# Down projection of the feed-forward block: where the Strassen-style weight sums S1 and S2 live, the DVE order around them, and when the first weight quarter may be reloaded

A Trainium2 kernel in raw Bass, reviewed for correctness before it was run.

## The reference

~~~python
import math
import jax, jax.numpy as jnp
from jax import lax
import numpy as np
D_MODEL = 1024
BATCH = 1
SEQ = 512
DEPTH = 2
DEC_BATCH = 8
DEC_SEQ = 1
PAST_LEN = 4096
PAGE_SIZE = 128
N_MIXERS = 2
N_ML = (DEPTH + 1) // 2
N_GD = DEPTH // 2
N_MEM = 256
D_FF = 2816
FFN_RES = 0.5
EPS = 1e-6
ML_HEADS = 4
ML_DV = D_MODEL // ML_HEADS
ML_DQK = ML_DV // 2
ML_CHUNK = 64
ML_PROJ = 2 * ML_HEADS * ML_DQK + 2 * D_MODEL + 2 * ML_HEADS
GD_HEADS = 8
GD_DK = 128
GD_DV = D_MODEL // GD_HEADS
GD_CONV = 4
GD_CHUNK = 64
GD_QKV = 2 * GD_HEADS * GD_DK + GD_HEADS * GD_DV
GD_PROJ = GD_QKV + GD_HEADS * GD_DV + 2 * GD_HEADS
XA_HEADS = 4
XA_DH = D_MODEL // XA_HEADS
kernel_name = 'hybrid_mlstm_gdn_macaron_memory_step'
def rms_norm(x, g):
    xf = x.astype(jnp.float32)
    y = xf * lax.rsqrt(jnp.mean(xf * xf, axis=-1, keepdims=True) + EPS)
    return (y * g.astype(jnp.float32)).astype(x.dtype)
def head_rms(x, g):
    y = x * lax.rsqrt(jnp.mean(x * x, axis=-1, keepdims=True) + EPS)
    return y * g.astype(jnp.float32)
def l2_normalize(x):
    return x * lax.rsqrt(jnp.sum(x * x, axis=-1, keepdims=True) + EPS)
def swiglu(h, w_gate, w_up, w_down):
    return (jax.nn.silu(h @ w_gate) * (h @ w_up)) @ w_down
def pad_time(a, pad, value):
    if pad == 0:
        return a
    widths = [(0, 0)] * a.ndim
    widths[1] = (0, pad)
    return jnp.pad(a, widths, constant_values=value)
def chunk_layout(length, chunk):
    c = min(chunk, length)
    n_chunks = -(-length // c)
    return c, n_chunks, n_chunks * c - length
def to_chunks(a, n_chunks, c):
    b = a.shape[0]
    return jnp.moveaxis(a.reshape((b, n_chunks, c) + a.shape[2:]), 1, 0)
def from_chunks(a, length):
    n_chunks, b, c = a.shape[:3]
    return jnp.moveaxis(a, 0, 1).reshape((b, n_chunks * c) + a.shape[3:])[:, :length]
def mlstm_chunked(q, k, v, i_pre, log_f, C0, n0, m0):
    length = q.shape[1]
    c, n_chunks, pad = chunk_layout(length, ML_CHUNK)
    xs = (pad_time(q, pad, 0.0), pad_time(k, pad, 0.0), pad_time(v, pad, 0.0),
          pad_time(i_pre, pad, -jnp.inf), pad_time(log_f, pad, 0.0))
    xs = tuple(to_chunks(a, n_chunks, c) for a in xs)
    incl = jnp.tril(jnp.ones((c, c), dtype=bool))
    def step(carry, inp):
        C, nv, m = carry
        qc, kc, vc, ic, fc = [jnp.moveaxis(a, 2, 1) for a in inp]
        b = jnp.cumsum(fc, axis=-1)
        a_inter = b + m[..., None]
        dmat = jnp.where(incl, b[..., :, None] - b[..., None, :] + ic[..., None, :], -jnp.inf)
        m_t = jnp.maximum(a_inter, jnp.max(dmat, axis=-1))
        w_inter = jnp.exp(a_inter - m_t)
        s_qk = jnp.einsum('bhtd,bhsd->bhts', qc, kc) * jnp.exp(dmat - m_t[..., None])
        num = w_inter[..., None] * jnp.einsum('bhtd,bhde->bhte', qc, C) + jnp.einsum('bhts,bhse->bhte', s_qk, vc)
        den = w_inter * jnp.einsum('bhtd,bhd->bht', qc, nv) + jnp.sum(s_qk, axis=-1)
        h = num / jnp.maximum(jnp.abs(den), jnp.exp(-m_t))[..., None]
        m_new = m_t[..., -1]
        w_k = jnp.exp(b[..., -1:] - b + ic - m_new[..., None])
        carry_decay = jnp.exp(b[..., -1] + m - m_new)
        C_new = carry_decay[..., None, None] * C + jnp.einsum('bhs,bhsd,bhse->bhde', w_k, kc, vc)
        n_new = carry_decay[..., None] * nv + jnp.einsum('bhs,bhsd->bhd', w_k, kc)
        return (C_new, n_new, m_new), jnp.moveaxis(h, 1, 2)
    (C, nv, m), hs = lax.scan(step, (C0, n0, m0), xs)
    return from_chunks(hs, length), C, nv, m
def gdn_chunked(q, k, v, beta, log_g, S0):
    length = q.shape[1]
    c, n_chunks, pad = chunk_layout(length, GD_CHUNK)
    xs = tuple(to_chunks(pad_time(a, pad, 0.0), n_chunks, c) for a in (q, k, v, beta, log_g))
    incl = jnp.tril(jnp.ones((c, c), dtype=bool))
    strict = jnp.tril(jnp.ones((c, c), dtype=bool), -1)
    eye = jnp.eye(c, dtype=jnp.float32)
    def step(S, inp):
        qc, kc, vc, bc, gc = [jnp.moveaxis(a, 2, 1) for a in inp]
        gam = jnp.cumsum(gc, axis=-1)
        decay = jnp.exp(jnp.where(incl, gam[..., :, None] - gam[..., None, :], -jnp.inf))
        kk = jnp.einsum('bhtd,bhsd->bhts', kc, kc)
        a_mat = jnp.where(strict, bc[..., :, None] * kk * decay, 0.0) + eye
        u = lax.linalg.triangular_solve(a_mat, bc[..., None] * vc, left_side=True, lower=True, unit_diagonal=True)
        w = lax.linalg.triangular_solve(a_mat, (bc * jnp.exp(gam))[..., None] * kc,
                                        left_side=True, lower=True, unit_diagonal=True)
        u = u - jnp.einsum('bhtd,bhde->bhte', w, S)
        qk = jnp.einsum('bhtd,bhsd->bhts', qc, kc) * decay
        o = jnp.einsum('bhtd,bhde->bhte', qc * jnp.exp(gam)[..., None], S) + jnp.einsum('bhts,bhse->bhte', qk, u)
        g_last = gam[..., -1]
        k_dec = kc * jnp.exp(g_last[..., None] - gam)[..., None]
        S_new = jnp.exp(g_last)[..., None, None] * S + jnp.einsum('bhsd,bhse->bhde', k_dec, u)
        return S_new, jnp.moveaxis(o, 1, 2)
    S, os_ = lax.scan(step, S0, xs)
    return from_chunks(os_, length), S
def mlstm_mixer(h, w_in, b_i, b_f, g_head, w_out, C0, n0, m0):
    bsz, length, _ = h.shape
    f32 = jnp.float32
    hq = ML_HEADS * ML_DQK
    p = h @ w_in
    q, k, v, o, ig, fg = jnp.split(
        p, [hq, 2 * hq, 2 * hq + D_MODEL, 2 * hq + 2 * D_MODEL, 2 * hq + 2 * D_MODEL + ML_HEADS], axis=-1)
    q = q.astype(f32).reshape(bsz, length, ML_HEADS, ML_DQK)
    k = k.astype(f32).reshape(bsz, length, ML_HEADS, ML_DQK) * ML_DQK ** -0.5
    v = v.astype(f32).reshape(bsz, length, ML_HEADS, ML_DV)
    i_pre = ig.astype(f32) + b_i.astype(f32)
    log_f = jax.nn.log_sigmoid(fg.astype(f32) + b_f.astype(f32))
    hh, C, n, m = mlstm_chunked(q, k, v, i_pre, log_f, C0.astype(f32), n0.astype(f32), m0.astype(f32))
    hh = head_rms(hh, g_head.reshape(ML_HEADS, ML_DV)).reshape(bsz, length, D_MODEL)
    out = (hh * jax.nn.sigmoid(o.astype(f32))).astype(h.dtype)
    return out @ w_out, C, n, m
def gdn_mixer(h, conv_prev, w_in, conv_w, a_log, dt_bias, g_out, w_out, S0):
    bsz, length, _ = h.shape
    f32 = jnp.float32
    p = h @ w_in
    qkv, z, b_pre, a_pre = jnp.split(p, [GD_QKV, GD_QKV + D_MODEL, GD_QKV + D_MODEL + GD_HEADS], axis=-1)
    ext = jnp.concatenate([conv_prev.astype(qkv.dtype), qkv], axis=1)
    conv = ext[:, 0:length] * conv_w[0]
    for j in range(1, GD_CONV):
        conv = conv + ext[:, j:j + length] * conv_w[j]
    conv = jax.nn.silu(conv).astype(f32)
    new_conv = ext[:, length:]
    q, k, v = jnp.split(conv, [GD_HEADS * GD_DK, 2 * GD_HEADS * GD_DK], axis=-1)
    q = l2_normalize(q.reshape(bsz, length, GD_HEADS, GD_DK)) * GD_DK ** -0.5
    k = l2_normalize(k.reshape(bsz, length, GD_HEADS, GD_DK))
    v = v.reshape(bsz, length, GD_HEADS, GD_DV)
    beta = jax.nn.sigmoid(b_pre.astype(f32))
    log_g = -jnp.exp(a_log.astype(f32)) * jax.nn.softplus(a_pre.astype(f32) + dt_bias.astype(f32))
    o, S = gdn_chunked(q, k, v, beta, log_g, S0.astype(f32))
    o = head_rms(o, g_out) * jax.nn.silu(z.astype(f32).reshape(bsz, length, GD_HEADS, GD_DV))
    return o.reshape(bsz, length, D_MODEL).astype(h.dtype) @ w_out, S, new_conv
def mem_kv(mem, g_mem, w_k, w_v):
    bsz = mem.shape[0]
    m = rms_norm(mem, g_mem)
    k = (m @ w_k).reshape(bsz, N_MEM, XA_HEADS, XA_DH)
    v = (m @ w_v).reshape(bsz, N_MEM, XA_HEADS, XA_DH)
    return k, v
def cross_attend(h, k, v, w_q, w_o):
    bsz, length, _ = h.shape
    q = (h @ w_q).reshape(bsz, length, XA_HEADS, XA_DH)
    s = jnp.einsum('blhd,bmhd->bhlm', q, k.astype(q.dtype)).astype(jnp.float32) * XA_DH ** -0.5
    p = jax.nn.softmax(s, axis=-1).astype(h.dtype)
    o = jnp.einsum('bhlm,bmhd->blhd', p, v.astype(h.dtype)).reshape(bsz, length, D_MODEL)
    return o @ w_o
def _trunk(x, mem_k, mem_v, ml_C, ml_n, ml_m, gd_S, gd_conv, P):
    new_C, new_n, new_m, new_S, new_conv = [], [], [], [], []
    for layer in range(DEPTH):
        j = layer // N_MIXERS
        x = x + FFN_RES * swiglu(rms_norm(x, P['g_ffn1'][layer]), P['ffn1_w_gate'][layer],
                                 P['ffn1_w_up'][layer], P['ffn1_w_down'][layer])
        h = rms_norm(x, P['g_mix'][layer])
        if layer % N_MIXERS == 0:
            y, C, n, m = mlstm_mixer(h, P['ml_w_in'][j], P['ml_b_i'][j], P['ml_b_f'][j], P['ml_g_head'][j],
                                     P['ml_w_out'][j], ml_C[j], ml_n[j], ml_m[j])
            new_C.append(C)
            new_n.append(n)
            new_m.append(m)
        else:
            y, S, cv = gdn_mixer(h, gd_conv[j], P['gd_w_in'][j], P['gd_conv_w'][j], P['gd_a_log'][j],
                                 P['gd_dt_bias'][j], P['gd_g_out'][j], P['gd_w_out'][j], gd_S[j])
            new_S.append(S)
            new_conv.append(cv)
        x = x + y
        x = x + cross_attend(rms_norm(x, P['g_xattn'][layer]), mem_k[layer], mem_v[layer],
                             P['xa_w_q'][layer], P['xa_w_o'][layer])
        x = x + FFN_RES * swiglu(rms_norm(x, P['g_ffn2'][layer]), P['ffn2_w_gate'][layer],
                                 P['ffn2_w_up'][layer], P['ffn2_w_down'][layer])
    y = rms_norm(x, P['g_final'])
    return y, jnp.stack(new_C), jnp.stack(new_n), jnp.stack(new_m), jnp.stack(new_S), jnp.stack(new_conv)
def setup_inputs(seed: int = 0) -> dict:
    key = jax.random.key(seed)
    ks = iter(jax.random.split(key, 48))
    def nrm(shape, scale):
        return jax.random.normal(next(ks), shape, jnp.float32) * scale
    def unif(shape, lo, hi):
        return jax.random.uniform(next(ks), shape, jnp.float32, lo, hi)
    def gain(shape):
        return 1.0 + nrm(shape, 0.02)
    D = D_MODEL
    s_d = D ** -0.5
    s_ff = D_FF ** -0.5
    dt = jnp.exp(unif((N_GD, GD_HEADS), math.log(1e-3), math.log(1e-1)))
    return {
        'x_prompt': nrm((BATCH, SEQ, D), 1.0),
        'x_sample': nrm((DEC_BATCH, DEC_SEQ, D), 1.0),
        'mem_prompt': nrm((BATCH, N_MEM, D), 1.0),
        'cache_mem_k': nrm((DEPTH, DEC_BATCH, N_MEM, XA_HEADS, XA_DH), 1.0),
        'cache_mem_v': nrm((DEPTH, DEC_BATCH, N_MEM, XA_HEADS, XA_DH), 1.0),
        'state_mlstm_C': nrm((N_ML, DEC_BATCH, ML_HEADS, ML_DQK, ML_DV), 0.1),
        'state_mlstm_n': nrm((N_ML, DEC_BATCH, ML_HEADS, ML_DQK), 0.1),
        'state_mlstm_m': nrm((N_ML, DEC_BATCH, ML_HEADS), 1.0),
        'state_gdn_S': nrm((N_GD, DEC_BATCH, GD_HEADS, GD_DK, GD_DV), 0.1),
        'state_gdn_conv': nrm((N_GD, DEC_BATCH, GD_CONV - 1, GD_QKV), 1.0),
        'g_ffn1': gain((DEPTH, D)),
        'ffn1_w_gate': nrm((DEPTH, D, D_FF), s_d),
        'ffn1_w_up': nrm((DEPTH, D, D_FF), s_d),
        'ffn1_w_down': nrm((DEPTH, D_FF, D), s_ff),
        'g_mix': gain((DEPTH, D)),
        'ml_w_in': nrm((N_ML, D, ML_PROJ), s_d),
        'ml_b_i': -2.0 + nrm((N_ML, ML_HEADS), 0.1),
        'ml_b_f': unif((N_ML, ML_HEADS), 3.0, 6.0),
        'ml_g_head': gain((N_ML, ML_HEADS * ML_DV)),
        'ml_w_out': nrm((N_ML, D, D), s_d),
        'gd_w_in': nrm((N_GD, D, GD_PROJ), s_d),
        'gd_conv_w': nrm((N_GD, GD_CONV, GD_QKV), GD_CONV ** -0.5),
        'gd_a_log': jnp.log(unif((N_GD, GD_HEADS), 1.0, 16.0)),
        'gd_dt_bias': dt + jnp.log(-jnp.expm1(-dt)),
        'gd_g_out': gain((N_GD, GD_DV)),
        'gd_w_out': nrm((N_GD, D, D), s_d),
        'g_xattn': gain((DEPTH, D)),
        'g_mem': gain((DEPTH, D)),
        'xa_w_q': nrm((DEPTH, D, D), s_d),
        'xa_w_k': nrm((DEPTH, D, D), s_d),
        'xa_w_v': nrm((DEPTH, D, D), s_d),
        'xa_w_o': nrm((DEPTH, D, D), s_d),
        'g_ffn2': gain((DEPTH, D)),
        'ffn2_w_gate': nrm((DEPTH, D, D_FF), s_d),
        'ffn2_w_up': nrm((DEPTH, D, D_FF), s_d),
        'ffn2_w_down': nrm((DEPTH, D_FF, D), s_ff),
        'g_final': gain((D,)),
    }
def reference(x_prompt, x_sample, mem_prompt, cache_mem_k, cache_mem_v, state_mlstm_C, state_mlstm_n,
              state_mlstm_m, state_gdn_S, state_gdn_conv, g_ffn1, ffn1_w_gate, ffn1_w_up, ffn1_w_down, g_mix,
              ml_w_in, ml_b_i, ml_b_f, ml_g_head, ml_w_out, gd_w_in, gd_conv_w, gd_a_log, gd_dt_bias, gd_g_out,
              gd_w_out, g_xattn, g_mem, xa_w_q, xa_w_k, xa_w_v, xa_w_o, g_ffn2, ffn2_w_gate, ffn2_w_up,
              ffn2_w_down, g_final):
    P = {
        'g_ffn1': g_ffn1, 'ffn1_w_gate': ffn1_w_gate, 'ffn1_w_up': ffn1_w_up, 'ffn1_w_down': ffn1_w_down,
        'g_mix': g_mix,
        'ml_w_in': ml_w_in, 'ml_b_i': ml_b_i, 'ml_b_f': ml_b_f, 'ml_g_head': ml_g_head, 'ml_w_out': ml_w_out,
        'gd_w_in': gd_w_in, 'gd_conv_w': gd_conv_w, 'gd_a_log': gd_a_log, 'gd_dt_bias': gd_dt_bias,
        'gd_g_out': gd_g_out, 'gd_w_out': gd_w_out,
        'g_xattn': g_xattn, 'xa_w_q': xa_w_q, 'xa_w_o': xa_w_o,
        'g_ffn2': g_ffn2, 'ffn2_w_gate': ffn2_w_gate, 'ffn2_w_up': ffn2_w_up, 'ffn2_w_down': ffn2_w_down,
        'g_final': g_final,
    }
    f32 = jnp.float32
    mks, mvs = [], []
    for layer in range(DEPTH):
        k, v = mem_kv(mem_prompt, g_mem[layer], xa_w_k[layer], xa_w_v[layer])
        mks.append(k)
        mvs.append(v)
    prompt_mem_k = jnp.stack(mks)
    prompt_mem_v = jnp.stack(mvs)
    zC = jnp.zeros((N_ML, BATCH, ML_HEADS, ML_DQK, ML_DV), f32)
    zn = jnp.zeros((N_ML, BATCH, ML_HEADS, ML_DQK), f32)
    zm = jnp.zeros((N_ML, BATCH, ML_HEADS), f32)
    zS = jnp.zeros((N_GD, BATCH, GD_HEADS, GD_DK, GD_DV), f32)
    zconv = jnp.zeros((N_GD, BATCH, GD_CONV - 1, GD_QKV), x_prompt.dtype)
    y_prompt, p_C, p_n, p_m, p_S, p_conv = _trunk(x_prompt, prompt_mem_k, prompt_mem_v, zC, zn, zm, zS, zconv, P)
    y_sample, s_C, s_n, s_m, s_S, s_conv = _trunk(x_sample, cache_mem_k, cache_mem_v, state_mlstm_C, state_mlstm_n,
                                                  state_mlstm_m, state_gdn_S, state_gdn_conv, P)
    return (y_prompt, y_sample, prompt_mem_k, prompt_mem_v, p_C, p_n, p_m, p_S, p_conv, s_C, s_n, s_m, s_S, s_conv)
_drawn_inputs = setup_inputs
def setup_inputs(seed=0):
    import zlib
    import numpy as np
    out = dict(_drawn_inputs(seed))
    spreads = {}
    factors = {'ml_g_head': 3.755,
     'gd_g_out': 24.777,
     'g_xattn': 8.0,
     'g_mem': 2.82,
     'g_ffn2': 4.733,
     'g_final': 7.184}
    for name, (base, spread) in spreads.items():
        noise = np.random.default_rng([zlib.crc32(name.encode()), seed]).standard_normal(out[name].shape)
        drawn = base * np.exp(spread * noise) if base else spread * noise
        out[name] = __import__('jax').numpy.asarray(drawn.astype(out[name].dtype))
    for name, factor in factors.items():
        out[name] = (out[name] * factor).astype(out[name].dtype)
    return out
~~~

## The kernel before

This version passed the check below.

Parts that the change does not touch are left out, as marked.

~~~python
from contextlib import ExitStack, contextmanager
import concourse.bass as bass
from concourse import mybir
ALU = mybir.AluOpType
ACT = mybir.ActivationFunctionType
AX = mybir.AxisListType
F32 = mybir.dt.float32
F32R = mybir.dt.float32r
BF16 = mybir.dt.bfloat16
P = 128
D = 1024
KC = D // P
LP = 512
NS = 8
T = LP + NS
TH = T // 2
FF = 2816
FC = FF // P
FH = FC // 2
SQ = 5
NTG = 5
TG = T // NTG
NMEM = 256
MT = NMEM // P
XH = 4
XD = D // XH
MLH = 4
MLQ = 512
GH = 8
EPS = 1e-6
TB = LP // P
BIG = 1e30
# ... lines 33 to 61 left out
def program(nc, a, o):
    with ExitStack() as ctx:
        def sb(name, shape, dt=F32):
            return ctx.enter_context(nc.sbuf_tensor(name, shape, dt))
        def sem(name):
            return ctx.enter_context(nc.semaphore(name))
# ... lines 68 to 77 left out
        R = sb("R", [P, T])
# ... lines 79 to 101 left out
        ctx.enter_context(nc.sbuf_tensor("region", [P, room // 4], F32))
        base_far = nc.sbuf_base
        room_far = 2 * ((SQ * TH * 4 + 31) // 32 * 32) + SQ * P * 4
        ctx.enter_context(nc.sbuf_tensor("far", [P, room_far // 4], F32))
        def placed(start, room):
# ... lines 107 to 111 left out
                t = nc.alloc_sbuf_tensor_at(name, shape, dt, offset=at[0])
                at[0] += (n + 31) // 32 * 32
                assert at[0] <= start + room, (name, at[0] - start - room)
                return t
            return put
        NP = FC
        AT_HID, AT_T = 12288, room - 2 * 4 * 4 * TH * 4
        assert AT_HID + FC * T * 4 <= AT_T
        wS = nc.alloc_sbuf_tensor_at("wS", [P, 4, 4, P], F32, offset=base)
        wq7 = nc.alloc_sbuf_tensor_at("wq7", [P, 2, 4, P], F32R, offset=base + 8192)
        hid = nc.alloc_sbuf_tensor_at("hid", [P, FC, T], F32, offset=base + AT_HID)
        hid_lo = nc.alloc_sbuf_tensor_at("hid_lo", [P, FC, T], F32R, offset=base + AT_HID)
        Bf = nc.alloc_sbuf_tensor_at("Bf", [P, KC, T], F32, offset=base + AT_HID + 4 * T * 4)
        Tf = nc.alloc_sbuf_tensor_at("Tf", [P, 4, 4, TH], F32, offset=base + AT_HID + 12 * T * 4)
        T_hi = nc.alloc_sbuf_tensor_at("T_hi", [P, 4, 4, TH], F32R, offset=base + AT_T)
        T_lo = nc.alloc_sbuf_tensor_at("T_lo", [P, 4, 4, TH], F32R, offset=base + AT_T + 4 * 4 * TH * 4)
        w2_hi = nc.alloc_sbuf_tensor_at("w2_hi", [P, KC * P], F32R, offset=base + AT_T + 3 * 4 * TH * 4)
        w2_lo = nc.alloc_sbuf_tensor_at("w2_lo", [P, KC * P], F32R, offset=base + AT_T + 7 * 4 * TH * 4)
        wraw = nc.alloc_sbuf_tensor_at("wraw", [P, 2, 4, 4, P], F32, offset=base_raw)
        wq = nc.alloc_sbuf_tensor_at("wq", [P, 7, 2, 4, P], F32R, offset=base_raw + 16384)
        snap = nc.alloc_sbuf_tensor_at("snap", [P, 2, 3, TH], F32, offset=base_tmp)
        def plain_high():
            at_hi, at_lo = base + AT_T, base + AT_T + 4 * 4 * TH * 4
            at = {10: base, 12: base + 2080, 14: base + 4160, 16: at_hi, 18: at_hi + 2080, 20: at_lo, 11: at_lo + 2080,
                  13: at_hi + 4160, 15: at_hi + 6240, 17: at_lo + 4160, 19: at_lo + 6240, 21: at_hi + 8320}
            return {n: nc.alloc_sbuf_tensor_at(f"hid_hi{n}", [P, T], F32R, offset=p) for n, p in at.items()}
        hid_hi = plain_high()
        def block_set(name, offset, dt=F32R):
            return nc.alloc_sbuf_tensor_at(name, [P, SQ, TH], dt, offset=offset)
        SET = (SQ * TH * 4 + 31) // 32 * 32
        set_hi = {n: block_set(f"set_hi{n}", p) for n, p in
                  {"B11": base + 6240, "B21": base_xg, "T1": base_xg + 2 * SET, "T2": base_xg + 3 * SET, "T3": base_xg + 4 * SET,
                   "B22": base_xg + 5 * SET, "T4": base + AT_T + 4 * 4 * TH * 4 + 8320}.items()}
        sum1, sum2 = block_set("sum1", base_far, F32), block_set("sum2", base_far + SET, F32)
        even, odd, left, right = slice(0, 2 * SQ, 2), slice(1, 2 * SQ, 2), slice(0, TH), slice(TH, T)
        set_f = {"B11": hid[:, even, left], "B21": hid[:, odd, left], "B22": hid[:, odd, right], "T1": sum1[:], "T2": sum2[:],
                 "T3": hid[:, even, right], "T4": hid[:, odd, left]}
        sum1_lo, sum2_lo = block_set("sum1_lo", base_far), block_set("sum2_lo", base_far + SET)
        b21_lo = block_set("b21_lo", base_xg + SET)
        set_lo = {"B11": hid_lo[:, even, left], "B21": b21_lo[:], "B22": hid_lo[:, odd, right], "T1": sum1_lo[:], "T2": sum2_lo[:],
                  "T3": hid_lo[:, even, right], "T4": hid_lo[:, odd, left]}
        S1f = nc.alloc_sbuf_tensor_at("S1f", [P, SQ * P], F32, offset=base_far + 2 * SET)
        ACC = ctx.enter_context(nc.psum_tensor("ACC", [P, 4, 512], F32))
        M = ctx.enter_context(nc.psum_tensor("M", [P, 4, 512], F32))
        w_in = [sem(f"w_in{s}") for s in range(4)]
        w_hi_done = sem("w_hi_done")
        w_split = sem("w_split")
        mm_done = sem("mm_done")
        acc_free = sem("acc_free")
        silu_done = sem("silu_done")
        q_in = [sem(f"q_in{b}") for b in range(2)]
        q_sum = sem("q_sum")
        q_high = sem("q_high")
        q_split = sem("q_split")
        q_mm = sem("q_mm")
        q_snap = sem("q_snap")
        q_post = sem("q_post")
        q_gate = sem("q_gate")
        q_hid = sem("q_hid")
        t_b = sem("t_b")
        t_f = sem("t_f")
        t_hi = sem("t_hi")
        t_ready = sem("t_ready")
        xg_hi_done = sem("xg_hi_done")
        xg_ready = sem("xg_ready")
        sq_done = sem("sq_done")
        ssq_added = sem("ssq_added")
        nrm_tok = sem("nrm_tok")
        nrm_ms = sem("nrm_ms")
        nrm_pow = sem("nrm_pow")
        nrm_bc = sem("nrm_bc")
        act_own = sem("act_own")
        dve_own = sem("dve_own")
        pool_own = sem("pool_own")
        ins_done = sem("ins_done")
        stored = sem("stored")
        cv_acc = sem("cv_acc")
        cv_silu = sem("cv_silu")
        VEC = ["g_ffn1:0", "g_ffn1:1", "g_mix:0", "g_mix:1", "g_xattn:0", "g_xattn:1", "g_mem:0", "g_mem:1",
               "g_ffn2:0", "g_ffn2:1", "g_final", "ml_g_head:0"]
        vec_at = {v: KC * n for n, v in enumerate(VEC)}
        def gcol(name, c):
            return cols[:, vec_at[name] + c:vec_at[name] + c + 1]
# ... lines 195 to 242 left out
        ML_QK, ML_V, ML_O = [phase(name, "proj", 8, KC, by4(cols_src(a["ml_w_in"][0][:, at * P:(at + 8) * P])),
# ... lines 244 to 246 left out
        ML_OUT = out_proj("ml_out", a["ml_w_out"][0], "g_xattn:0", 0)
# ... lines 248 to 257 left out
        GD_K = phase("gd_k", "conv", 8, KC, by4(cols_src(a["gd_w_in"][0][:, 1024:2048])), norm=n_norm[0], n0=8)
        GD_Q = phase("gd_q", "conv", 8, KC, by4(cols_src(a["gd_w_in"][0][:, 0:1024])), n0=0)
        GD_V = phase("gd_v", "conv", 8, KC, by4(cols_src(a["gd_w_in"][0][:, 2048:3072])), n0=16)
        GD_CONV = [GD_K, GD_Q, GD_V]
        CONV = list(range(8, 16)) + list(range(8)) + list(range(16, 24))
        n_norm[0] += 1
        GD_Z = phase("gd_z", "projz", 8, KC, by4(cols_src(a["gd_w_in"][0][:, 3072:4096])), n0=24)
        GD_OUT = out_proj("gd_out", a["gd_w_out"][0], "g_xattn:1", 1)
        XA1 = attn_phases(1)
        FF21 = ffn(2, 1, "g_final")
        N_NORM = n_norm[0]
# ... lines 269 to 273 left out
        XG = 2 * KC * T * 4
# ... lines 275 to 305 left out
        scr_m = nc.dram_tensor("scr_m", (MLH, LP), F32).ap()
# ... lines 307 to 330 left out
        RING = 4
# ... lines 332 to 344 left out
        NT = [put(f"NT{c}", [P, GH, P]) for c in range(TB)]
# ... lines 346 to 359 left out
        W = nc.alloc_sbuf_tensor_at("W", [P, 32, 32], F32, offset=base_tmp)
# ... lines 361 to 364 left out
        scr_n = nc.dram_tensor("scr_n", (TB, GH, 4, 32, 32), F32).ap()
        scr_w = nc.dram_tensor("scr_w", (TB, GH, 4, 32, 32), F32).ap()
        scr_x = nc.dram_tensor("scr_x", (TB, GH, 4, 32, 32), F32).ap()
# ... lines 368 to 723 left out
        WFIRST = ["A11p", "A12p", "A21p", "A22p", "A11s", "A12s", "S1", "S2", "S4", "S3", "A22s"]
        WNEXT = ["A11", "A12", "S1", "S2", "S4", "S3", "A21", "A22"]
        each = lambda first, later: [(0, n) for n in first] + [(p, n) for p in (1, 2, 3) for n in later]
        dn_hw = steps("dn_hw", each(WFIRST, WNEXT))
        dn_lw = steps("dn_lw", each(WFIRST, WNEXT))
        dn_sum = steps("dn_sum", each(["S1", "S3", "S2", "S4"], ["S1", "S3", "S2", "S4"]))
        dn_pe = steps("dn_pe", each([f"w{n}" for n in range(1, 11)], ["u0", "u1", "u2", "u3", "u4", "u5", "u6", "x", "u7"]))
        dn_snap = steps("dn_snap", each(["s1", "s5", "s3"], ["s1", "s5", "s3"]))
        dn_dve = steps("dn_dve", each(["s2", "a", "b"], ["s2", "a", "b"]))
        T_PART = [(1, 0), (1, 1), (1, 2), (2, 0), (1, 3), (2, 1), (1, 4), (2, 2), (2, 3), (2, 4), (3, 0), (3, 1), (3, 2), (3, 3), (3, 4)]
# ... lines 734 to 750 left out
        XA = [XA0, XA1]
# ... lines 752 to 754 left out
        HALF = {1: [(0, 0)], 2: [(0, 1), (1, 0)], 3: [(1, 1)], 4: [(2, 0), (2, 1)], 5: [(3, 0)], 6: [(3, 1), (4, 0)],
# ... lines 756 to 758 left out
        VAL = [[0], [1, 2], [3], [4, 5, 6], [7]]
# ... lines 760 to 787 left out
        SETUP = loads_of_setup()
        NVEC = 9
# ... lines 790 to 897 left out
        class Quads:
            ORDER, FIRST, LAST = "1245637", "125637", "1456372"
            SLOT = {"1": 0, "5": 1, "6": 2, "7": 3, "2": 4, "3": 5}
            PAIRS = {"12": slice(0, 5, 4), "57": slice(1, 4, 2), "63": slice(2, 6, 3)}
            N_MM, N_SPLIT, N_POST = 7 * (NP - 2), 4 * (NP - 2) + 1, 3 * (NP - 2) + 1
# ... lines 903 to 952 left out
            def sp(self, sp, ph, m0=2, m1=NP):
                f = ph.ff
                for m in range(m0, m1):
# ... lines 956 to 960 left out
                    for t in (1, 0):
                        at = 2 * (1 - t)
                        sp.dma_start(wraw[:, m % 2, at:at + 2].rearrange("p i k c -> p (i k) c"),
                                     ph.tile(m, t)).then_inc(q_in[m % 2], 16)
# ... lines 965 to 1326 left out
                dve.tensor_tensor(y, y, self.scale(u, 0), ALU.mult).then_inc(q_hid if u % 2 else q_gate, 1)
            def dve(self, dve, own, ph, first=False):
                f = ph.ff
                self.dve_plain(dve, own, ph, first)
                for u in range(2, NP - 1):
                    if u > 2:
                        self.c22(dve, f, u - 1)
                        self.low(dve, ph, u, "63")
                        self.low(dve, ph, u, "57")
                        self.half2(dve, f, u - 1)
                    self.total(dve, f, u + 1, "57")
                    if u > 2:
                        self.c21(dve, f, u - 1)
                    self.low(dve, ph, u + 1, "12" if u < NP - 2 else "1")
                    self.total(dve, f, u + 1, "6")
                    self.low(dve, ph, u + 1, "4")
                    self.total(dve, f, u + 1, "3")
                    if 0 <= u - 4 < len(T_PART):
                        DN.sum_t(dve, ph, *T_PART[u - 4])
                    self.c1(dve, f, u)
                    self.full1(dve, f, u)
                u = NP - 1
                self.c22(dve, f, u - 1)
                self.low(dve, ph, u, "63")
                self.low(dve, ph, u, "57")
                self.half2(dve, f, u - 1)
                self.c21(dve, f, u - 1)
                self.low(dve, ph, u, "2")
                for n in (10, 12, 14):
                    DN.plain_low(dve, f, n)
                DN.low(dve, f, 0, "A11p")
                self.c12(dve, f, u)
                self.c22(dve, f, u)
                for n in (16, 18):
                    DN.plain_low(dve, f, n)
                self.c11(dve, f, u)
                self.full1(dve, f, u)
                self.half2(dve, f, u)
                self.c21(dve, f, u)
        Q = Quads()
        class Down:
            QUARTER = {"A11": 0, "A12": 1, "S2": 0, "S4": 1, "S3": 2, "A21": 2, "A22": 3}
            FIRST = {"A11p": 0, "A12p": 6, "A21p": 12, "A22p": 0, "A11s": 6, "A12s": 12, "S1": 17, "S2": 0, "S4": 6, "S3": 12,
                     "A22s": 17}
            NEXT = {"A11": 0, "A12": FH, "S1": 0, "S2": SQ, "S4": FH, "S3": FH + SQ, "A21": 0, "A22": FH}
            def bank(self, p, n):
                return (ACC if p % 2 == 0 else M)[:, "YZVX".index(n), 0:TH]
            def banks(self, p, t):
                return (ACC if p % 2 == 0 else M)[:, 2 * t:2 * t + 2, 0:TH]
            def partial(self, p, n):
                return self.bank(1 if p == 0 else p, n)
            def extent(self, p, name):
                if p > 0 and name in ("A11", "A12", "A22"):
                    return 0, FH
                if name == "A21" or name[-1] == "p":
                    return SQ, FH
                return 0, SQ
            def source(self, p, name):
                if name == "S1":
                    return S1f[:]
                a, b = self.extent(p, name)
                return raw[:, self.QUARTER[name.rstrip("ps")], a * P:b * P]
            def weights(self, w, p, name):
                a, b = self.extent(p, name)
                k = (self.FIRST if p == 0 else self.NEXT)[name]
                return w[:].rearrange("p s c -> p (s c)")[:, k * P:(k + b - a) * P]
            def sp_room(self, sp, f, p, j):
                n = ["S4", "S4", "S3", "A22s"][j] if p == 1 else ["S2", "S4", "A21", "A22"][j]
                dn_lw.wait(sp, p - 1, n, r=f)
            def sp(self, sp, ph):
                f = ph.ff
                for p in range(4):
                    for j in range(4):
                        if p == 0:
                            Q.sp_room(sp, f, j)
                        else:
                            self.sp_room(sp, f, p, j)
                        sp.dma_start(raw[:, j, 0:FH * P].rearrange("p (k c) -> p k c", c=P), ph.src(p, j)).then_inc(dn_in[j], 16)
            def three(self, pe, out, p, name, k, hi, lo, begin=False):
                c = slice(k * P, k * P + P)
                wh, wl = self.weights(w_hi, p, name)[:, c], self.weights(w_lo, p, name)[:, c]
                pe.matmul(out, wh, hi, start=begin, stop=False, skip_group_check=True)
                pe.matmul(out, wh, lo, start=False, stop=False, skip_group_check=True)
                return pe.matmul(out, wl, hi, start=False, stop=True, skip_group_check=True)
            def tile(self, pe, p, n, name, t, right, begin=False):
                m = slice(TH, T) if right else slice(0, TH)
                k = t // 2 - self.extent(p, name)[0]
                return self.three(pe, self.bank(p, n), p, name, k, hid_hi[t][:, m], hid_lo[:, t, m], begin)
            def tiles(self, pe, p, n, name, odd, right, begin=False):
                for t in range(2 * SQ + odd, FC, 2):
                    mm = self.tile(pe, p, n, name, t, right, begin and t == 2 * SQ)
                return mm
            def product(self, pe, f, p, out, name, b, begin=False):
                if p == 0:
                    dn_hl.wait(pe, b, r=f)
                for k in range(SQ):
                    mm = self.three(pe, out, p, name, k, set_hi[b][:, k], set_lo[b][:, k], begin and k == 0)
                return mm
            def pe_first(self, pe, f):
                weights = lambda n: dn_lw.wait(pe, 0, n, r=f)
                tile_low = lambda t: dn_hl.wait(pe, "p", t, r=f)
                X, V = self.partial(0, "X"), self.partial(0, "V")
                weights("A11p")
                pe.wait_ge(q_post, Q.post(f, NP - 2, "21"))
                for name in ("A11p", "A12p"):
                    odd = name == "A12p"
                    if odd:
                        weights("A12p")
                    for t in range(2 * SQ + odd, FC - 2, 2):
                        tile_low(t)
                        for right in range(2):
                            self.tile(pe, 0, "YZ"[right], name, t, right, t == 2 * SQ)
                for name, t in (("A11p", FC - 2), ("A12p", FC - 1)):
                    tile_low(t)
                    for right in range(2):
                        mm = self.tile(pe, 0, "YZ"[right], name, t, right)
# ... lines 1443 to 1453 left out
                dn_pe.done(self.product(pe, f, 0, self.bank(0, "Y"), "A12s", "B21"), 0, "w5")
                weights("S1")
                dn_pe.done(self.product(pe, f, 0, V, "S1", "T1", True), 0, "w6")
                weights("S2")
                dn_snap.wait(pe, 0, "s1", r=f)
                dn_pe.done(self.product(pe, f, 0, X, "S2", "T2"), 0, "w7")
                weights("S4")
                dn_pe.done(self.product(pe, f, 0, self.bank(0, "Z"), "S4", "B22"), 0, "w8")
                weights("S3")
                dn_dve.wait(pe, 0, "s2", r=f)
                dn_pe.done(self.product(pe, f, 0, X, "S3", "T3"), 0, "w9")
                weights("A22s")
                dn_pe.done(self.product(pe, f, 0, self.bank(0, "V"), "A22s", "T4"), 0, "w10")
            def pe_next(self, pe, f, p):
                weights = lambda n: dn_lw.wait(pe, p, n, r=f)
                snap = lambda n, q=p: dn_snap.wait(pe, q, n, r=f)
                Y, Z, V, X = [self.bank(p, n) for n in "YZVX"]
                weights("A11")
                if p >= 2:
                    dn_dve.wait(pe, p - 2, "b", r=f)
                self.tiles(pe, p, "Y", "A11", 0, 0, True)
                self.tiles(pe, p, "Z", "A11", 0, 1, True)
                if p == 1:
                    dn_dve.wait(pe, 0, "b", r=f)
                dn_pe.done(self.product(pe, f, p, X, "A11", "B11", True), p, "u0")
                weights("A12")
                self.tiles(pe, p, "Y", "A12", 1, 0)
                self.tiles(pe, p, "Z", "A12", 1, 1)
                dn_pe.done(self.product(pe, f, p, Y, "A12", "B21"), p, "u1")
                weights("S1")
                dn_pe.done(self.product(pe, f, p, V, "S1", "T1", True), p, "u2")
                weights("S2")
                snap("s1")
                dn_pe.done(self.product(pe, f, p, X, "S2", "T2"), p, "u3")
                weights("S4")
                dn_pe.done(self.product(pe, f, p, Z, "S4", "B22"), p, "u4")
                weights("S3")
                dn_dve.wait(pe, p, "s2", r=f)
                dn_pe.done(self.product(pe, f, p, X, "S3", "T3"), p, "u5")
                weights("A21")
                snap("s5")
                self.tiles(pe, p, "V", "A21", 0, 0, True)
                snap("s3")
                dn_pe.done(self.tiles(pe, p, "X", "A21", 0, 1), p, "u6")
                weights("A22")
                dn_pe.done(self.tiles(pe, p, "X", "A22", 1, 1), p, "x")
                self.tiles(pe, p, "V", "A22", 1, 0)
                dn_pe.done(self.product(pe, f, p, V, "A22", "T4"), p, "u7")
            def pe(self, pe, ph):
                self.pe_first(pe, ph.ff)
# ... lines 1504 to 1518 left out
            def set_high(self, act, f, b):
# ... lines 1520 to 1524 left out
                elif b[0] == "T":
                    dn_t.wait(act, int(b[1]), SQ - 1, r=f)
                dn_hh.done(act.activation(set_hi[b][:], set_f[b], ACT.Copy), b)
            def set_low(self, dve, f, b):
# ... lines 1529 to 1534 left out
            def high(self, act, f, p, name):
                if name[0] == "A":
                    act.wait_ge(dn_in[self.QUARTER[name.rstrip("ps")]], 16 * (4 * f + p + 1))
                else:
                    dn_sum.wait(act, p, name, r=f)
                if p == 0 and name[-1] == "p" and name != "A22p":
                    act.wait_ge(q_mm, Q.made(f, NP - 1, "7" if name == "A21p" else "6"))
                elif p == 0:
                    dn_pe.wait(act, 0, {"A22p": "w1", "A11s": "w1", "A12s": "w2", "S1": "w2", "S2": "w3", "S4": "w4", "S3": "w5",
                                        "A22s": "w6"}[name], r=f)
                elif name in ("A11", "A12"):
                    dn_pe.wait(act, p - 1, ("w8" if p == 1 else "u6") if name == "A11" else "w10" if p == 1 else "u7", r=f)
                else:
                    dn_pe.wait(act, p, {"S1": "u0", "S2": "u0", "S4": "u1", "S3": "u1", "A21": "u3", "A22": "u5"}[name], r=f)
                dn_hw.done(act.activation(self.weights(w_hi, p, name), self.source(p, name), ACT.Copy), p, name)
            def low(self, dve, f, p, name):
                dn_hw.wait(dve, p, name, r=f)
                if p == 0 and name in ("A12p", "A21p"):
                    dve.wait_ge(q_mm, Q.made(f, NP - 1, "3" if name == "A12p" else "4"))
                dn_lw.done(dve.tensor_tensor(self.weights(w_lo, p, name), self.source(p, name),
                                             self.weights(w_hi, p, name).bitcast(F32), ALU.subtract), p, name)
            def keep_part(self, act, f, p, name):
# ... lines 1557 to 1577 left out
            def act_first(self, act, f):
# ... lines 1579 to 1586 left out
                self.high(act, f, 0, "A12s")
                self.high(act, f, 0, "S1")
                self.set_high(act, f, "T4")
                self.set_high(act, f, "T2")
                self.high(act, f, 0, "S2")
                self.keep_part(act, f, 0, "s1")
                self.set_high(act, f, "B22")
                self.high(act, f, 0, "S4")
                self.high(act, f, 0, "S3")
                self.keep_part(act, f, 0, "s5")
                self.set_high(act, f, "T3")
                self.high(act, f, 0, "A22s")
            def act(self, act, ph):
                f = ph.ff
                self.act_first(act, f)
                self.high(act, f, 1, "A11")
                self.keep_part(act, f, 0, "s3")
                self.square(act, ph, 0)
                for p in (1, 2, 3):
                    self.high(act, f, p, "A12")
                    self.square(act, ph, 2 * p - 1)
                    self.keep_part(act, f, p, "s1")
                    self.high(act, f, p, "S1")
                    self.high(act, f, p, "S2")
                    self.high(act, f, p, "S4")
                    self.high(act, f, p, "S3")
                    self.keep_part(act, f, p, "s5")
                    self.high(act, f, p, "A21")
                    self.keep_part(act, f, p, "s3")
                    self.high(act, f, p, "A22")
                    if p < 3:
                        self.square(act, ph, 2 * p)
                        self.high(act, f, p + 1, "A11")
                for c in range(6):
                    act_gain(act, c, ph.gain)
# ... lines 1622 to 1648 left out
                dn_dve.done(dve.scalar_tensor_tensor(x[:, c, :], y, 0.5, x[:, c, :], ALU.mult, ALU.add), p, "ab"[t])
            def half(self, dve, own, p, right):
                m = slice(TH, T) if right else slice(0, TH)
                y, c = tmp[:, 2, m], 2 * p + 1
                own.link(dve.tensor_tensor(y, self.bank(p, "X" if right else "V"), y, ALU.add))
                own.link(dve.tensor_tensor(y, y, R[:, m], ALU.mult))
                return dve.scalar_tensor_tensor(x[:, c, m], y, 0.5, x[:, c, m], ALU.mult, ALU.add)
            def dve_first(self, dve, f):
                self.low(dve, f, 0, "A12p")
                for n in (11, 13, 15, 17, 19, 20, 21):
                    self.plain_low(dve, f, n)
                self.low(dve, f, 0, "A21p")
                self.set_low(dve, f, "B11")
                self.sum_s(dve, f, 0, "S1")
                self.low(dve, f, 0, "A22p")
                self.low(dve, f, 0, "A11s")
                self.sum_s(dve, f, 0, "S3")
                self.set_low(dve, f, "B21")
                self.low(dve, f, 0, "A12s")
                self.sum_t4(dve, f)
                self.set_low(dve, f, "T1")
                self.low(dve, f, 0, "S1")
                self.sum_s(dve, f, 0, "S2")
                self.set_low(dve, f, "T2")
                self.low(dve, f, 0, "S2")
                self.sum_s(dve, f, 0, "S4")
                self.set_low(dve, f, "B22")
                self.low(dve, f, 0, "S4")
                self.low(dve, f, 0, "S3")
                self.step_two(dve, f, 0)
                self.set_low(dve, f, "T3")
                self.low(dve, f, 0, "A22s")
                self.set_low(dve, f, "T4")
            def dve(self, dve, own, ph):
                f = ph.ff
                self.dve_first(dve, f)
                self.low(dve, f, 1, "A11")
                self.post(dve, own, ph, 0, 0)
                for p in (1, 2, 3):
                    self.post(dve, own, ph, p - 1, 1)
                    self.low(dve, f, p, "A12")
                    for n in ("S1", "S3", "S2"):
                        self.sum_s(dve, f, p, n)
                    self.low(dve, f, p, "S1")
                    self.sum_s(dve, f, p, "S4")
                    for n in ("S2", "S4", "S3"):
                        self.low(dve, f, p, n)
                    self.step_two(dve, f, p)
                    self.low(dve, f, p, "A21")
                    self.post(dve, own, ph, p, 0)
                    self.low(dve, f, p, "A22")
                    if p < 3:
                        self.low(dve, f, p + 1, "A11")
                gains = ph.gain != "g_final"
                for c in range(7 if gains else 0):
                    dve_chunk(dve, c, ph.res, ph.gain)
                if ph.next:
                    self.next_low(dve, ph, 0)
                dn_snap.wait(dve, 3, "s3", r=f)
                dn_pe.wait(dve, 3, "x", r=f)
                self.half(dve, own, 3, True)
                dn_pe.wait(dve, 3, "u7", r=f)
                dn_dve.done(self.half(dve, own, 3, False), 3, "b")
                if ph.next:
                    self.next_low(dve, ph, 1)
                if gains:
                    dve_chunk(dve, 7, ph.res, ph.gain)
            def sum_t(self, dve, ph, t, k):
                f = ph.ff
                b11, b12, b22 = hid[:, 2 * k, left], hid[:, 2 * k, right], hid[:, 2 * k + 1, right]
                if k == 0:
                    dve.wait_ge(acc_free, ph.t0 + 4)
                else:
                    dve.wait_ge(q_hid, Q.gated(f, 2 * k))
                    dve.wait_ge(q_post, Q.post(f, 2 * k + 1, "21"))
                if t == 1:
                    ins = dve.tensor_tensor(sum1[:, k], b12, b11, ALU.subtract)
                elif t == 2:
                    dn_t.wait(dve, 1, k, r=f)
                    ins = dve.tensor_tensor(sum2[:, k], b22, sum1[:, k], ALU.subtract)
                else:
                    dn_t.wait(dve, 2, k, r=f)
                    ins = dve.tensor_tensor(b12, b22, b12, ALU.subtract)
                dn_t.done(ins, t, k)
            def sum_t4(self, dve, f):
                b21 = hid[:, odd, left]
                dn_t.wait(dve, 2, SQ - 1, r=f)
                dn_hl.wait(dve, "B21", r=f)
                dn_t.done(dve.tensor_tensor(b21, b21, sum2[:], ALU.subtract), "T4")
            def sum_s(self, dve, f, p, name):
                r = 4 * f + p
                at = lambda n: raw[:, self.QUARTER[n], 0:SQ * P]
                if name == "S1":
                    dve.wait_ge(dn_in[2], 16 * (r + 1))
                    dve.wait_ge(dn_in[3], 16 * (r + 1))
                    ins = dve.tensor_tensor(S1f[:], at("A21"), at("A22"), ALU.add)
                elif name == "S3":
                    dve.wait_ge(dn_in[0], 16 * (r + 1))
                    ins = dve.tensor_tensor(at("S3"), at("A11"), at("S3"), ALU.subtract)
                elif name == "S2":
                    dn_sum.wait(dve, p, "S3", r=f)
                    ins = dve.tensor_tensor(at("S2"), at("A22"), at("S3"), ALU.subtract)
                else:
                    dve.wait_ge(dn_in[1], 16 * (r + 1))
                    dn_sum.wait(dve, p, "S2", r=f)
                    ins = dve.tensor_tensor(at("S4"), at("A12"), at("S2"), ALU.subtract)
                dn_sum.done(ins, p, name)
        DN = Down()
        rm = keep[:, 392:394]
        macc = keep[:, 390:392]
        sc = keep[:, 0:64]
        P32 = keep[0:32, 64:320]
        def cached(n):
            return k01[n] if n < 2 else cache[:, (n - 2) % RING]
        def cache_src(l, n):
            return a["cache_mem_k" if n < NS else "cache_mem_v"][l, n % NS].rearrange("(m p) h d -> p m (h d)", p=P)
        def pool_first_keys(pool, l, phs):
            pool.wait_ge(mm_done, phs[0].u0)
            for n in range(2):
                pool.dma_start(k01[n][:], cache_src(l, n)).then_inc(k_first[n], 16)
        def pool_cache(pool, l, phs):
            for n in range(2, 2 * NS):
                if n < 2 + RING:
                    pool.wait_ge(mm_done, phs[1].u0 + n - 2)
                elif n < NS + RING:
                    at_dve.wait(pool, "sc", n - RING, r=l)
                else:
                    at_pe.wait(pool, "pv", n - NS - RING, r=l)
                pool.dma_start(cached(n), cache_src(l, n)).then_inc(c_in[(n - 2) % RING], 16)
        def cache_wait(eng, l, n):
            if n < 2:
                eng.wait_ge(k_first[n], 16 * (l + 1))
                return
            s = (n - 2) % RING
            eng.wait_ge(c_in[s], 16 * (l * (4 if s < 2 else 3) + (n - 2) // RING + 1))
        def sp_mem(sp, l, phs):
            if l >= 0:
                sp.wait_ge(mm_done, phs[0].u0)
            sp.dma_start(memN[:], a["mem_prompt"][0].rearrange("(m p) d -> p m d", p=P)).then_inc(at_in, 16)
        def sp_kv_out(sp, l):
            at_act.wait(sp, "kvN", 1, r=l)
            sp.dma_start(o["mem_k"][l].rearrange("(m p) d -> p m d", p=P), kN[:]).then_inc(k_out, 16)
            at_act.wait(sp, "vst", r=l)
            sp.dma_start(o["mem_v"][l].rearrange("(m p) d -> p m d", p=P), vN[:]).then_inc(v_out, 16)
        def act_mem(act, own, l, ready):
            def squares():
                ready()
# ... lines 1796 to 1877 left out
        SCALE = float(XD) ** -0.5
# ... lines 1879 to 2113 left out
        ML_UPD = [2, 0, 3, 1]
# ... lines 2115 to 2142 left out
        class MLstm:
# ... lines 2144 to 2147 left out
            SB = keep[:, 64:164].rearrange("p (h x) -> p h x", h=MLH)
# ... lines 2149 to 2719 left out
        MLX = MLstm()
        G2 = range(2)
        UPDATES = list(range(GH))
# ... lines 2723 to 2773 left out
        class Gdn:
# ... lines 2775 to 2779 left out
            SB = keep[:, 400:560].rearrange("p (h x) -> p h x", h=GH)
# ... lines 2781 to 2787 left out
            U = keep[:, 824:888].rearrange("p (h b) -> p h b", b=NS)
# ... lines 2789 to 2791 left out
            HIGH = [2, 0, 3, 1]
# ... lines 2793 to 2964 left out
            def pe(self, pe):
                A = lambda g: ACC[:, 2 * g, :]
                B = lambda g: ACC[:, 2 * g + 1, :]
                C = lambda g: M[:, 2 * g, :]
                E = lambda g: M[:, 2 * g + 1, :]
# ... lines 2970 to 3473 left out
            def dve(self, dve, own):
# ... lines 3475 to 3477 left out
                C = lambda g: self.four(M[:, 2 * g, :])
                E = lambda g: self.four(M[:, 2 * g + 1, :])
# ... lines 3480 to 3498 left out
                def state(c):
                    for g in G2:
                        gd_pe.wait(dve, "ds", c, g)
                        gd_pe.wait(dve, "o", c, g)
                        A = ACC[:, 2 * g, :] if c < TB - 1 else M[:, 2 + g, :]
# ... lines 3504 to 3640 left out
        GDX = Gdn()
# ... lines 3642 to 3647 left out
        NRES = n_res[0] - 1
# ... lines 3649 to 3911 left out
_INS = ['x_prompt', 'x_sample', 'mem_prompt', 'cache_mem_k', 'cache_mem_v', 'state_mlstm_C', 'state_mlstm_n',
# ... lines 3913 to 3916 left out
_OUTS = [("y_prompt", (LP, D), (1, LP, D)), ("y_sample", (NS, D), (NS, 1, D)),
# ... lines 3918 to 3923 left out
def kernel(**inputs):
# ... lines 3925 to 3931 left out
    for name in _INS:
        v = _np.ascontiguousarray(inputs[name])
        arrays[f"in_{name}"] = v
        a[name] = nc.dram_tensor(f"in_{name}", v.shape, _mybir.dt.from_np(v.dtype), kind="ExternalInput").ap()
    for name, shape, _ in _OUTS:
        o[name] = nc.dram_tensor(f"out_{name}", shape, F32, kind="ExternalOutput").ap()
# ... lines 3938 to 3941 left out
~~~

## The change

The down projection forms weight combinations S1 to S4 from four raw quarters, then splits each into high and low parts. S2 used to overwrite the A11 quarter, so the next pass's A11 could not be loaded until S2 had been consumed. The change puts S2 in the scratch that S1 has just vacated, renamed `Sf`, and moves the S2 sum behind the low split of S1 in passes 1 to 3. The first quarter is then free once S3 has been formed, so the SP queue may prefetch the next A11 earlier.

~~~diff
--- before.py
+++ after.py
@@ -149,9 +149,9 @@
         sum1_lo, sum2_lo = block_set("sum1_lo", base_far), block_set("sum2_lo", base_far + SET)
         b21_lo = block_set("b21_lo", base_xg + SET)
         set_lo = {"B11": hid_lo[:, even, left], "B21": b21_lo[:], "B22": hid_lo[:, odd, right], "T1": sum1_lo[:], "T2": sum2_lo[:],
                   "T3": hid_lo[:, even, right], "T4": hid_lo[:, odd, left]}
-        S1f = nc.alloc_sbuf_tensor_at("S1f", [P, SQ * P], F32, offset=base_far + 2 * SET)
+        Sf = nc.alloc_sbuf_tensor_at("Sf", [P, SQ * P], F32, offset=base_far + 2 * SET)
         ACC = ctx.enter_context(nc.psum_tensor("ACC", [P, 4, 512], F32))
         M = ctx.enter_context(nc.psum_tensor("M", [P, 4, 512], F32))
         w_in = [sem(f"w_in{s}") for s in range(4)]
         w_hi_done = sem("w_hi_done")
@@ -1364,9 +1364,9 @@
                 self.half2(dve, f, u)
                 self.c21(dve, f, u)
         Q = Quads()
         class Down:
-            QUARTER = {"A11": 0, "A12": 1, "S2": 0, "S4": 1, "S3": 2, "A21": 2, "A22": 3}
+            QUARTER = {"A11": 0, "A12": 1, "S4": 1, "S3": 2, "A21": 2, "A22": 3}
             FIRST = {"A11p": 0, "A12p": 6, "A21p": 12, "A22p": 0, "A11s": 6, "A12s": 12, "S1": 17, "S2": 0, "S4": 6, "S3": 12,
                      "A22s": 17}
             NEXT = {"A11": 0, "A12": FH, "S1": 0, "S2": SQ, "S4": FH, "S3": FH + SQ, "A21": 0, "A22": FH}
             def bank(self, p, n):
@@ -1381,19 +1381,22 @@
                 if name == "A21" or name[-1] == "p":
                     return SQ, FH
                 return 0, SQ
             def source(self, p, name):
-                if name == "S1":
-                    return S1f[:]
+                if name in ("S1", "S2"):
+                    return Sf[:]
                 a, b = self.extent(p, name)
                 return raw[:, self.QUARTER[name.rstrip("ps")], a * P:b * P]
             def weights(self, w, p, name):
                 a, b = self.extent(p, name)
                 k = (self.FIRST if p == 0 else self.NEXT)[name]
                 return w[:].rearrange("p s c -> p (s c)")[:, k * P:(k + b - a) * P]
             def sp_room(self, sp, f, p, j):
-                n = ["S4", "S4", "S3", "A22s"][j] if p == 1 else ["S2", "S4", "A21", "A22"][j]
-                dn_lw.wait(sp, p - 1, n, r=f)
+                if j == 0:
+                    dn_sum.wait(sp, p - 1, "S3", r=f)
+                else:
+                    n = ["S4", "S3" if p == 1 else "A21", "A22s" if p == 1 else "A22"][j - 1]
+                    dn_lw.wait(sp, p - 1, n, r=f)
             def sp(self, sp, ph):
                 f = ph.ff
                 for p in range(4):
                     for j in range(4):
@@ -1686,11 +1689,12 @@
                 self.post(dve, own, ph, 0, 0)
                 for p in (1, 2, 3):
                     self.post(dve, own, ph, p - 1, 1)
                     self.low(dve, f, p, "A12")
-                    for n in ("S1", "S3", "S2"):
-                        self.sum_s(dve, f, p, n)
+                    self.sum_s(dve, f, p, "S1")
+                    self.sum_s(dve, f, p, "S3")
                     self.low(dve, f, p, "S1")
+                    self.sum_s(dve, f, p, "S2")
                     self.sum_s(dve, f, p, "S4")
                     for n in ("S2", "S4", "S3"):
                         self.low(dve, f, p, n)
                     self.step_two(dve, f, p)
@@ -1740,19 +1744,19 @@
                 at = lambda n: raw[:, self.QUARTER[n], 0:SQ * P]
                 if name == "S1":
                     dve.wait_ge(dn_in[2], 16 * (r + 1))
                     dve.wait_ge(dn_in[3], 16 * (r + 1))
-                    ins = dve.tensor_tensor(S1f[:], at("A21"), at("A22"), ALU.add)
+                    ins = dve.tensor_tensor(Sf[:], at("A21"), at("A22"), ALU.add)
                 elif name == "S3":
                     dve.wait_ge(dn_in[0], 16 * (r + 1))
                     ins = dve.tensor_tensor(at("S3"), at("A11"), at("S3"), ALU.subtract)
                 elif name == "S2":
                     dn_sum.wait(dve, p, "S3", r=f)
-                    ins = dve.tensor_tensor(at("S2"), at("A22"), at("S3"), ALU.subtract)
+                    ins = dve.tensor_tensor(Sf[:], at("A22"), at("S3"), ALU.subtract)
                 else:
                     dve.wait_ge(dn_in[1], 16 * (r + 1))
                     dn_sum.wait(dve, p, "S2", r=f)
-                    ins = dve.tensor_tensor(at("S4"), at("A12"), at("S2"), ALU.subtract)
+                    ins = dve.tensor_tensor(at("S4"), at("A12"), Sf[:], ALU.subtract)
                 dn_sum.done(ins, p, name)
         DN = Down()
         rm = keep[:, 392:394]
         macc = keep[:, 390:392]
~~~

## The check

The check is the build for the chip, then a run in the instruction-level simulator with its race detector on. The run must end, and the outputs must be finite and agree with the reference within bounds. The ways it can end:

A. it passes
B. a data race: two accesses to the same memory (SBUF, PSUM or DRAM) that nothing orders, a PSUM bank conflict among them
C. a semaphore race: a wait that different increments can meet, or an increment or clear that is not ordered with a wait and can change what the wait sees
D. deadlock or hang: instructions wait on each other for ever, whether the build finds the cycle, the simulator stops, or the run times out
E. NaN or inf turns up in an output or on the way
F. wrong values: finite, but they differ from the reference by more than the check allows
G. a read of memory that was never written or still holds another tile's data, or an access out of bounds
H. the build refuses the kernel: no space, an operand or instruction that the hardware rules do not allow, or a check of the builder such as low-precision accumulation
I. the chip stops the program with an error

## The review, before the run

Two things carry risk: the double use of `Sf`, and the earlier reload of `raw[:, 0]`.

**`Sf`, S1 then S2.** DVE writes S1. ACT reads it in `high(..., "S1")`, and DVE reads it in `low(..., "S1")`. S2 then overwrites it.
- The ACT read is closed because `low` begins with `dn_hw.wait(dve, p, name, r=f)`, and the S2 sum follows that `low` on DVE.
- In passes 1 to 3 the new order is S1, S3, low S1, S2, S4. In `dve_first`, low S1 already stood before `sum_s(dve, f, 0, "S2")`.
- What remains is a write after a read on one in-order engine. The passing version had the same pattern: S3 rewrites `raw[:, 2]` in place right after S1 reads it, with no wait on S1.

**`Sf`, S2 then the next S1.** S2's readers are ACT's high, DVE's low and the S4 sum.
- The S4 sum reads fresh DVE output and keeps `dn_sum.wait(dve, p, "S2", r=f)`.
- ACT's high S2 waits for `dn_sum` S2, and low S2 waits for that high.
- The next S1 sum comes after low S2 and the S4 sum in DVE order, in every pass and in the next feed-forward block.

**`raw[:, 0]`.** Its remaining readers are A11p and A11s (pass 0) or A11 (later), high and low, plus the S3 sum.
- In pass 0, low A11p is issued in `Quads.dve` and low A11s stands before `sum_s(dve, f, 0, "S3")`. In later passes low A11 comes at the end of the preceding pass.
- Each low waits for its high, so S3's completion covers the ACT reads as well.
- S2 and S4 no longer touch this quarter. `dn_sum.wait(sp, p - 1, "S3", r=f)` is therefore sufficient.
- Letting a later DVE completion cover earlier DVE reads is not new. The old wait on low S2 covered the S4 sum's read the same way.

**Other quarters.** For j = 1, 2, 3 the new list with `[j - 1]` gives S4, then S3 or A21, then A22s or A22. These match the old entries for p = 1 and for p > 1.

**Counts.** `dn_sum` is declared S1, S3, S2, S4 for every pass, and DVE still completes them in that order. That is four increments per pass and 16 per block, so S3 is step 4p + 2 within the block. SP is only another waiter. `dn_in[0]` still gains 16 per pass. Both waiters of pass p, ACT's A11 highs and the S3 sum, have passed before SP may issue the next load, so no later increment can satisfy an old wait.

**Deadlock.** In passes 1 to 3, DVE now blocks on ACT's high S1 before forming S2.
- Ahead of that high, ACT has A12, a square, `keep_part` s1, and its own waits on `dn_sum` S1 and `u0`.
- PE's `u0` needs low A11 and earlier `dn_dve` steps. None of these needs S2.
- ACT reaches high S2 only after high S1, so there is no cycle. SP's first wait moves earlier and adds no dependency.

**Shapes and values.** S2 has extent (0, SQ), which is 640 columns, exactly `Sf`. Its dtype stays F32. S2 is still A22 − S3 and S4 is still A12 − S2, so the arithmetic is unchanged. `QUARTER["S2"]` is gone, and neither `source` nor `sum_s` looks it up. `high` consults the table only for names beginning with A.

**Least trust: `Sf` against code left out.** The scratch now stays live until low S2 in pass 3, where it used to be free after low S1. A later tenant of the `far` region that started on the earlier event would collide. The neighbouring `sum2_lo` is read by PE until `u3`, which itself needs low S2, so a release covering the whole region is already late enough. A leftover `S1f` would also break the build, but nothing shown suggests one.

Chances: A 90%, B 4%, C 1%, D 1%, E 0.5%, F 1.5%, G 0.5%, H 1.4%, I 0.1%.

Forecast: A.

## The result

The version failed with a data race.

~~~text
RaceCondition: Single-core race (core 0)
WRITE(Sf_87) without proper synchronization with prior op READ(Sf_87) which is DVE instruction #325, but this WRITE is only synchronized with DVE instructions through #321.
Prior Instruction I-22338 : DVE TensorTensor wait:S[dn_hw]>=7 out=[dt.float32r@w_lo_set+2176:[[2816, 128], [1, 640]]] in=[dt.float32@Sf_87_set:[[640, 128], [1, 640]], dt.float32@w_hi_set+2176:[[2816, 128], [1, 640]]] op=AluOpType.subtract  update:S[dn_lw]++1
Current Instruction I-22340 : DVE TensorTensor wait:S[dn_sum]>=2 out=[dt.float32@Sf_87_set:[[640, 128], [1, 640]]] in=[dt.float32@raw_set+4224:[[5632, 128], [1, 640]], dt.float32@raw_set+2816:[[5632, 128], [1, 640]]] op=AluOpType.subtract  update:S[dn_sum]++1
~~~

## The repair

A later version passed the same check. Against the failing version:

~~~diff
--- before.py
+++ after.py
@@ -1739,24 +1739,27 @@
                 dn_t.wait(dve, 2, SQ - 1, r=f)
                 dn_hl.wait(dve, "B21", r=f)
                 dn_t.done(dve.tensor_tensor(b21, b21, sum2[:], ALU.subtract), "T4")
             def sum_s(self, dve, f, p, name):
                 r = 4 * f + p
                 at = lambda n: raw[:, self.QUARTER[n], 0:SQ * P]
                 if name == "S1":
                     dve.wait_ge(dn_in[2], 16 * (r + 1))
                     dve.wait_ge(dn_in[3], 16 * (r + 1))
+                    if p > 0:
+                        dn_lw.wait(dve, p - 1, "S2", r=f)
                     ins = dve.tensor_tensor(Sf[:], at("A21"), at("A22"), ALU.add)
                 elif name == "S3":
                     dve.wait_ge(dn_in[0], 16 * (r + 1))
                     ins = dve.tensor_tensor(at("S3"), at("A11"), at("S3"), ALU.subtract)
                 elif name == "S2":
                     dn_sum.wait(dve, p, "S3", r=f)
+                    dn_lw.wait(dve, p, "S1", r=f)
                     ins = dve.tensor_tensor(Sf[:], at("A22"), at("S3"), ALU.subtract)
                 else:
                     dve.wait_ge(dn_in[1], 16 * (r + 1))
                     dn_sum.wait(dve, p, "S2", r=f)
                     ins = dve.tensor_tensor(at("S4"), at("A12"), Sf[:], ALU.subtract)
                 dn_sum.done(ins, p, name)
         DN = Down()
         rm = keep[:, 392:394]
         macc = keep[:, 390:392]
~~~

## Which parts matter

Each of these was run through the same check:

- only the part of the repair at lines 1748 to 1748 (from `ins = dve.tensor_tensor(Sf[:], at("A21"), at("A22"), ALU.add)`) of the failing version: failed with a data race, as before
- only the part of the repair at lines 1754 to 1754 (from `ins = dve.tensor_tensor(Sf[:], at("A22"), at("S3"), ALU.subtract)`) of the failing version: passed the check

## Why

The reported fault is in pass 0 of the first feed-forward block. `Sf` takes two sums in turn, and nothing makes the second write wait for the last read of the first.

The tool's two instructions can be identified from their operands.
- I-22338 waits for `S[dn_hw]>=7`, and S1 is the seventh name in `WFIRST`. It writes `w_lo` at 2176 = 17 × 128, which is `FIRST["S1"]`. It is `self.low(dve, f, 0, "S1")`, which reads `Sf`.
- I-22340 waits for `S[dn_sum]>=2` and reads `raw` at 4224 = 3 × 1408 (A22) and 2816 = 2 × 1408 (S3). It is `sum_s(dve, f, 0, "S2")`, which writes `Sf`.

The S2 sum has one wait, `dn_sum.wait(dve, p, "S3", r=f)`. S3's sum stands before `low` S1 in `dve_first`, so its completion says nothing about that later read. The order there is: sum S3, `set_low` B21, `low` A12s, `sum_t4`, `set_low` T1, `low` S1, sum S2.

If each call is one instruction, `low` S1 being #325 makes `set_low` B21 #321 and the S3 sum #320. `sum_t4` waits for `dn_hl` B21, which fits "only synchronized with DVE instructions through #321". The body of `set_low` is left out, so this count is an inference.

Before the change the same wait was enough. S2 then overwrote `raw[:, 0]`, whose last readers were `low` A11s and the S3 sum. Completion of S3 covered both. Moving the destination to `Sf` moved the last reader to after S3, and the wait did not move with it.

`low` S1 waits for ACT through `dn_hw`, so ACT's read of `Sf` is ordered. Only DVE's own read is not. The checker does not accept DVE program order for this pair.

The repair line that counts is `dn_lw.wait(dve, p, "S1", r=f)` before the S2 sum. I-22338 itself carries `update:S[dn_lw]++1`, so the wait orders the write after that read has completed. This is a real ordering, not a way of hiding the report. The run with this part alone passed.

The other part, `dn_lw.wait(dve, p - 1, "S2", r=f)` before the next S1, failed alone as before and is not needed for the check. A path already exists:
- PE waits for `weights("S2")` and `weights("S4")` before `w8`. In later passes those waits stand before `u6`.
- ACT's high A11 of the next pass waits for `w8` or `u6`.
- DVE's `low` A11 waits for that high, and it stands before the next S1 sum.

The earlier reload of `raw[:, 0]` in `sp_room` stayed in the passing version and has no part in the fault. Nor have the renaming and the `QUARTER` edit.

Two things are not settled. Passes 1 to 3 have `low` S1 directly before the S2 sum, so the same report is likely there, but the tool stopped at pass 0. Also, in passes 1 to 3 the S3 sum overwrites `raw[:, 2]` right after the S1 sum read it, its one wait being on `dn_in[0]` and not on that sum, and this passes. S3 also reads those bytes itself. Whether that is why the checker accepts it is not shown.

## On a chip

Harm on a chip is not shown. The Trainium skill's page "VectorE: DVE Perf Modes" measures stale data for a read after a write between consecutive Vector instructions without a semaphore, but it reports no measurement of a later write overtaking an earlier instruction's read. What the run establishes is only that the checker objects.

## The review in hindsight

The review found the exact pair and then let it go: "What remains is a write after a read on one in-order engine. The passing version had the same pattern: S3 rewrites `raw[:, 2]` in place right after S1 reads it, with no wait on S1."

It assumed that program order on DVE satisfies the detector, and it rested that on one precedent. The precedent differs from this case: S3 is in place and reads the bytes it overwrites, while the S2 sum does not read `Sf`.

The code showed the opposite habit two calls before `low` S1. `sum_t4` has `dn_hl.wait(dve, "B21", r=f)` before it overwrites `hid[:, odd, left]`, the source that `set_f` names for DVE's own `set_low` B21. `set_lo["B21"]` lies elsewhere, so that wait appears to guard a read before a write, though the body of `set_low` is left out.

Asking which DVE instruction each wait of the S2 sum covers would also have shown the hole. `dn_sum` S3 ends before `low` S1. The review did note that "a later DVE completion" may cover earlier reads, but did not apply that test to this pair, where the completion waited for is an earlier one. It then placed its least trust in code left out and gave B 4%.

## What to carry to other kernels

When a result is moved to another buffer, list that buffer's last readers anew and check that every one of them is ordered before the new write, usually by some wait of the writer or an explicit drain. A wait that was enough for the old destination may end before the new one's last read. Reads by the writer's own engine belong on the list: this race detector refused a write after a read within DVE, though it stood later in program order. One accepted same-engine pair is not proof that the next will be accepted.
